# A change to a kernel

A Trainium2 kernel in Tile. Each change is traced through the code before it is run; then its result is given, and at the end why.

## The inputs

From the reference program:

~~~python
D_MODEL = 1024
BATCH = 1
SEQ = 256
DEPTH = 2
D_FF = 2816
CONV_K = 4
SSM_EXPAND = 2
SSM_INNER = SSM_EXPAND * D_MODEL
SSM_HEAD_DIM = 64
SSM_HEADS = SSM_INNER // SSM_HEAD_DIM
SSM_GROUPS = 4
SSM_STATE = 128
SSM_CONV_DIM = SSM_INNER + 2 * SSM_GROUPS * SSM_STATE
SSM_CHUNK = 128
DN_HEADS = 8
DN_HEAD_K = 128
DN_HEAD_V = 128
DN_K_DIM = DN_HEADS * DN_HEAD_K
DN_V_DIM = DN_HEADS * DN_HEAD_V
DN_CONV_DIM = 2 * DN_K_DIM + DN_V_DIM
DN_CHUNK = 64
IN_SPLIT_SIZES = (SSM_INNER, SSM_CONV_DIM, SSM_HEADS,
                  DN_CONV_DIM, DN_V_DIM, DN_HEADS, DN_HEADS,
                  D_MODEL, D_MODEL)
IN_DIM = sum(IN_SPLIT_SIZES)
EPS = 1e-6
kernel_name = "hybrid_ssd_gdn_macaron_trunk"
_drawn_inputs = setup_inputs
def setup_inputs(seed: int = 0) -> dict:
    key = jax.random.key(seed)
    k = jax.random.split(key, 23)
    f32 = jnp.float32
    def dense(kk, shape, fan_in):
        return jax.random.normal(kk, shape, f32) * fan_in ** -0.5
    def gain(kk, shape):
        return 1.0 + 0.02 * jax.random.normal(kk, shape, f32)
    def dt_bias(kk, shape):
        u = jax.random.uniform(kk, shape, f32)
        dt = jnp.exp(u * (math.log(0.1) - math.log(1e-3)) + math.log(1e-3))
        return dt + jnp.log(-jnp.expm1(-dt))
    def a_log(kk, shape):
        return jnp.log(jax.random.uniform(kk, shape, f32, 1.0, 16.0))
    L = DEPTH
    return {
        "x": jax.random.normal(k[0], (BATCH, SEQ, D_MODEL), f32),
        "ffn1_norm": gain(k[1], (L, D_MODEL)),
        "ffn1_w_in": dense(k[2], (L, D_MODEL, 2 * D_FF), D_MODEL),
        "ffn1_w_out": dense(k[3], (L, D_FF, D_MODEL), D_FF),
        "mix_norm": gain(k[4], (L, D_MODEL)),
        "w_in": dense(k[5], (L, D_MODEL, IN_DIM), D_MODEL),
        "ssm_conv_w": dense(k[6], (L, CONV_K, SSM_CONV_DIM), CONV_K),
        "ssm_conv_b": 0.02 * jax.random.normal(k[7], (L, SSM_CONV_DIM), f32),
        "ssm_dt_bias": dt_bias(k[8], (L, SSM_HEADS)),
        "ssm_a_log": a_log(k[9], (L, SSM_HEADS)),
        "ssm_d": 1.0 + 0.1 * jax.random.normal(k[10], (L, SSM_HEADS), f32),
        "ssm_norm": gain(k[11], (L, SSM_INNER)),
        "ssm_w_branch": dense(k[12], (L, SSM_INNER, D_MODEL), SSM_INNER),
        "dn_conv_w": dense(k[13], (L, CONV_K, DN_CONV_DIM), CONV_K),
        "dn_dt_bias": dt_bias(k[14], (L, DN_HEADS)),
        "dn_a_log": a_log(k[15], (L, DN_HEADS)),
        "dn_norm": gain(k[16], (L, DN_HEAD_V)),
        "dn_w_branch": dense(k[17], (L, DN_V_DIM, D_MODEL), DN_V_DIM),
        "w_out": dense(k[18], (L, D_MODEL, D_MODEL), D_MODEL),
        "ffn2_norm": gain(k[19], (L, D_MODEL)),
        "ffn2_w_in": dense(k[20], (L, D_MODEL, 2 * D_FF), D_MODEL),
        "ffn2_w_out": dense(k[21], (L, D_FF, D_MODEL), D_FF),
        "final_norm": gain(k[22], (D_MODEL,)),
    }
def setup_inputs(seed=0):
    import zlib
    import numpy as np
    out = dict(_drawn_inputs(seed))
    spreads = {}
    factors = {'ffn1_norm': 3.879,
     'ssm_conv_b': 2.948,
     'ssm_norm': 17.561,
     'dn_norm': 29.208,
     'ffn2_norm': 5.748,
     'final_norm': 7.957}
    for name, (base, spread) in spreads.items():
        noise = np.random.default_rng([zlib.crc32(name.encode()), seed]).standard_normal(out[name].shape)
        drawn = base * np.exp(spread * noise) if base else spread * noise
        out[name] = __import__('jax').numpy.asarray(drawn.astype(out[name].dtype))
    for name, factor in factors.items():
        out[name] = (out[name] * factor).astype(out[name].dtype)
    return out
~~~

## The kernel

This version passes the check below. Parts that the changes do not touch are left out, as marked.

~~~python
from contextlib import ExitStack
import concourse.bass as bass
import concourse.tile as tile
from concourse import mybir
from concourse._compat import with_exitstack
F32 = mybir.dt.float32
F32R = mybir.dt.float32r
I32 = mybir.dt.int32
AF = mybir.ActivationFunctionType
ALU = mybir.AluOpType
AX = mybir.AxisListType
PSUM = bass.MemoryType.PSUM
DRAM = bass.MemoryType.DRAM
P = 128
D = 1024
S = 256
DEPTH = 2
FF = 2816
EPS = 1e-6
KT = D // P
FC = FF // 256
GS = 4
LPW = 48 * 5 + 16 + 1
RPW = 112
CW = 7 * P
PRI = 400
NRAW = 5
NSPL = 5
START = 2
PLACES = 6 * [40]
TURN = (17, 19)
FFN = "f" + 8 * "c" + "A" + 4 * "c" + "A" + 4 * "c" + "A" + 2 * "c" + "A" + 2 * "c" + "BdBBBddddd"
PAIRS = [(1, 2), (3, 4), (5, 6), (7, 8)]
DIRECT = [0, 1, 18, 19, 20, 21]
ORDER = """
# ... lines 36 to 40 left out
def trunk_kernel(ctx, tc, x, wst, wsm, norms, lpar, rpar, cst, out):
    nc = tc.nc
    V, A, G, PE = nc.vector, nc.scalar, nc.gpsimd, nc.tensor
    cpool = ctx.enter_context(tc.tile_pool(name="cpool", bufs=1))
    wpool = ctx.enter_context(tc.tile_pool(name="wpool", bufs=1))
    slots = ctx.enter_context(tc.tile_pool(name="slots", bufs=1))
    s2 = ctx.enter_context(tc.tile_pool(name="s2", bufs=9))
    sm = ctx.enter_context(tc.tile_pool(name="sm", bufs=1))
    accp = ctx.enter_context(tc.tile_pool(name="accp", bufs=4, space=PSUM))
    trp = ctx.enter_context(tc.tile_pool(name="trp", bufs=4, space=PSUM))
    dram = ctx.enter_context(tc.tile_pool(name="dram", bufs=2, space=DRAM))
    def act(o, i, func=AF.Copy, **kw):
        return A.activation(out=o, in_=i, func=func, **kw)
    def tt(o, a, b, op):
        return V.tensor_tensor(out=o, in0=a, in1=b, op=op)
    def stt(o, a, s, b, op0, op1):
        return V.scalar_tensor_tensor(out=o, in0=a, scalar=s, in1=b, op0=op0, op1=op1)
    def ts(o, a, s1, op0, sc2=None, op1=None):
        if op1 is None:
            return V.tensor_scalar(out=o, in0=a, scalar1=s1, scalar2=None, op0=op0)
        return V.tensor_scalar(out=o, in0=a, scalar1=s1, scalar2=sc2, op0=op0, op1=op1)
    def f(ap):
        return ap.bitcast(F32)
    def tmp2(name):
        return s2.tile([P, 512], F32, tag="s2", name=name)
    def trb(name):
        return trp.tile([P, 512], F32, tag="tr", name=name)
    def accb(name):
        return accp.tile([P, 512], F32, tag="acc", name=name)
    def small(shape, name, bufs=2):
        return sm.tile(shape, F32, tag=name, name=name, bufs=bufs)
# ... lines 72 to 74 left out
    def plan_plain(j, n):
        for i in range(j, j + n):
            stream.append(("w", i))
            plan.append(("d", [len(stream) - 1], len(stream)))
        return j + n
# ... lines 80 to 117 left out
    n_forms = len(plan)
    state = {"loaded": 0, "prepped": 0, "taken": 0, "last": None, "hold": False, "behind": {}, "late": {}, "first": 0, "turns": {}, "first_chunk": False, "cap": n_forms}
    raws, halves = {}, {}
    def tile_of(i):
        return wst[i // 2, :, (i % 2) * 1024 :][:, 0:1024]
    def add_to(r, i):
        G.dma_start(out=r[:], in_=tile_of(i), accum_op=ALU.add)
    def load(j):
        kind, i = stream[j][:2]
# ... lines 127 to 129 left out
        if kind == "y":
            r = slots.tile([P, 1024], F32, tag=f"y{state['first']}", name="wsum")
            state["first"] = (state["first"] + 1) % 4
        else:
            r = wpool.tile([P, 1024], F32, tag="wraw", name="wraw", bufs=NRAW)
        with ExitStack() as behind:
            if kind != "w":
                behind.enter_context(tc.issue_after(state["last"].ins))
            state["last"] = nc.sync.dma_start(r[:], tile_of(i))
        raws[j] = r
    def prep(i):
        kind, js, _ = plan[i]
        hi = wpool.tile([P, 1024], F32R, tag="whi", name="whi", bufs=NSPL)
        lo = wpool.tile([P, 1024], F32R, tag="wlo", name="wlo", bufs=NSPL)
        r = raws[js[0]]
        with ExitStack() as behind:
# ... lines 146 to 148 left out
            if kind in ("q1", "q2"):
                to, by = (raws[k][:] for k in js[1:])
                tt(to, to, by, ALU.add)
            if i in state["late"]:
                behind.enter_context(tc.issue_after(state["late"].pop(i).ins))
            tt(lo[:], r[:], f(hi[:]), ALU.subtract)
        if kind == "q0":
            tt(r[:], r[:], raws[js[2]][:], ALU.add)
# ... lines 157 to 161 left out
    def ahead(key, n, fn):
        while state[key] < n:
            fn(state[key])
            state[key] += 1
    def take():
        j = state["taken"]
        state["taken"] = j + 1
        ahead("loaded", limit[min(j + NSPL, n_forms) - 1], load)
        ahead("prepped", min(j + 1 if state["hold"] else j + NSPL, n_forms, state["cap"]), prep)
        return halves.pop(j)
    def rsqrt(o, v, shape):
        state["pow"] = G.tensor_tensor(out=o, in0=v, in1=mhalf[:, 0:1].to_broadcast(shape), op=ALU.pow)
    def norm_vec(i):
        nw = cpool.tile([P, D], F32, tag="nw", name="nw")
        with tc.issue_after(state["last"].ins):
            nc.sync.dma_start(nw[:], norms[i].partition_broadcast(P))
        return [nw[:, n * 512 : (n + 1) * 512] for n in range(2)]
    h = cpool.tile([P, 2, D], F32, name="h")
    cs = cpool.tile([P, CW], F32, name="cs")
    row = slots.tile([1, D], F32, tag="y0", name="row")
    nc.scalar.dma_start(row[:], norms[0:1, :])
    nc.scalar.dma_start(cs[:, 0:P], cst[:, 0:P])
    for t in range(2):
        for n in range(2):
            nc.sync.dma_start(
                h[:, t, n * 512 : (n + 1) * 512], x[t * P : (t + 1) * P, n * 512 : (n + 1) * 512]
            )
    ahead("loaded", 4, load)
    nc.sync.dma_start(cs[:, P:CW], cst[:, P:CW])
    ident = cs[:, 0:P]
    U = cs[:, P : 2 * P]
    UU = cs[:, P : 3 * P]
    LIMN = cs[:, 3 * P : 3 * P + 64]
    LIMT = cs[:, 3 * P + 64 : 4 * P]
    SEL = [cs[:, 4 * P : 5 * P], cs[:, 5 * P : 6 * P]]
    LAST = cs[:, 6 * P : 7 * P]
    mhalf = cpool.tile([P, 1], F32, name="mhalf")
    V.memset(mhalf[:], -0.5)
    one = cpool.tile([1, P], F32, name="one")
# ... lines 201 to 204 left out
    Y = [cpool.tile([P, 512], F32, name=f"Y{i}") for i in range(2)]
    for y in Y:
        G.memset(y[:], 0.0)
    uW = cpool.tile([P, KT * 2 * S + 64], F32R, name="uW")
    uT = uTh = uTl = None
    places = list(PLACES)
    def place_input():
        nonlocal uT, uTh, uTl
        o = places.pop(0)
        uT = uW[:, o : o + KT * 2 * S].rearrange("p (k o t) -> p k o t", k=KT, o=2)
        uTh, uTl = uT[:, :, 0], uT[:, :, 1]
    def rstd_of(t):
        ss = small([P, 2], "ss")
        for n in range(2):
            junk = tmp2("junk")
            state["square"] = act(junk[:], h[:, t, n * 512 : (n + 1) * 512], AF.Square, scale=1.0 / 32.0, accum_out=ss[:, n : n + 1])
        z = small([P, 2], "zz")
        ts(z[:, 0:1], ss[:, 0:1], ss[:, 1:2], ALU.add, EPS, ALU.add)
        rsqrt(z[:, 1:2], z[:, 0:1], [P, 1])
        return z[:, 1:2]
    def rms_chain(t, nw):
        r = rstd_of(t)
        hns = []
        for n in range(2):
            hn = tmp2("hn")
            ins = stt(hn[:], h[:, t, n * 512 : (n + 1) * 512], r, nw[n], ALU.mult, ALU.mult)
            hns.append(hn)
        def turn(n):
            bank = trb("hnT")
            for k in range(4):
                PE.transpose(bank[:, k * P : (k + 1) * P], hns[n][:, k * P : (k + 1) * P], ident)
            oh = uTh[:, 4 * n : 4 * n + 4, t * P : (t + 1) * P]
            ol = uTl[:, 4 * n : 4 * n + 4, t * P : (t + 1) * P]
            bv = bank[:].rearrange("p (k t) -> p k t", k=4)
            return [act(oh, bv), tt(ol, bv, f(oh), ALU.subtract)]
        return ins, turn
    def norm_first(nw):
        place_input()
        with tc.high_priority(offset=PRI):
            _, turn0 = rms_chain(0, nw)
            ins, turn1 = rms_chain(1, nw)
            state["behind"][0], state["late"][0] = [state["square"].ins], ins
            ahead("prepped", 1, prep)
            with tc.issue_after(state["whi"].ins):
# ... lines 249 to 251 left out
        for i in range(1, 4):
            state["behind"][i] = [done[0].ins]
            state["late"][i] = done[1]
        state["turns"] = {8: (turn0, 1), 11: (turn1, 1)}
        state["first_chunk"] = True
    def norm_in(nw, add):
        place_input()
        for t in range(2):
# ... lines 260 to 273 left out
            else:
                state["behind"][n + 4] = (state["square"].ins, ins.ins)
                state["late"][n + 2] = added
                state["late"][n + 3] = ins
                state["turns"] = {i: (turn, n_) for n_, i in enumerate(TURN)}
                state["cap"] = n + 4
    def mm3(ps, lh, ll, rh, rl, start, stop):
        PE.matmul(ps, lh, rh, start=start, stop=False)
        PE.matmul(ps, lh, rl, start=False, stop=False)
        return PE.matmul(ps, ll, rh, start=False, stop=stop)
    def mm3w(ps, wh, wl, mh, ml, start, stop, cut=False):
        PE.matmul(ps, wh, mh, start=start, stop=False)
        if cut:
            PE.matmul(ps[:, :P], wh, ml[:, :P], start=False, stop=False)
            PE.matmul(ps[:, P:], wh, ml[:, P:], start=False, stop=False)
        else:
            PE.matmul(ps, wh, ml, start=False, stop=False)
        PE.matmul(ps, wl, mh, start=False, stop=stop)
    def tok_chunk(ps, ks):
# ... lines 293 to 298 left out
        for t, k0, (wh, wl) in order:
# ... lines 300 to 307 left out
            for j, (st, mv) in enumerate(three):
                ins = PE.matmul(ps[t][:], st, mv, start=k0 == 0 and j == 0, stop=k0 == KT - 2 and j == 5)
                if i in state["turns"]:
# ... lines 311 to 313 left out
                    if not state["turns"] and state["cap"] < n_forms:
                        state["late"][state["cap"]] = state["input"][1]
                        state["cap"] = n_forms
                i += 1
# ... lines 318 to 360 left out
    def residual(po, nw):
        def add(t):
            banks = [(po[t][n][:], n * 512) for n in range(2)]
            if nw is None and t == 1:
                banks.append((po[2][:, 0:256], 768))
            for bank, c0 in banks:
                hv = h[:, t, c0 : c0 + bank.shape[-1]]
                ins = stt(hv, bank, 0.5, hv, ALU.mult, ALU.add)
            return ins
        if nw is None:
            return add
        norm_in(nw, add)
    def close(po, stat, n_k, nw):
        out_chunks(po, stat, list(range(2)), n_k - 1, group=2)
        out_chunks(po, stat, list(range(2, n_k - NSPL)), n_k - 1)
        state["hold"] = True
        out_chunks(po, stat, list(range(n_k - NSPL, n_k)), n_k - 1, group=NSPL, split=nw is None)
        return residual(po, nw)
    def block_products(todo, begin, end):
        for bank, st, prs in todo:
            wh, wl = take()
            for i, p in enumerate(prs):
                sh, sl = st(p)
                c = slice(i * 512, (i + 1) * 512)
                mm3(bank[:], sh, sl, wh[:, c], wl[:, c], begin and i == 0, end and i == 1)
    def join(pb):
        hv = [[h[:, t, n * 512 : (n + 1) * 512] for n in range(2)] for t in range(2)]
        half, u2, u4, u3, u5 = (tmp2(n) for n in ("half", "u2", "u4", "u3", "u5"))
        def onto(o, u):
            G.dma_start(out=o, in_=u[:], accum_op=ALU.add)
        act(half[:], pb[1][:], scale=0.5)
        onto(hv[0][0], half)
        stt(u2[:], pb[6][:], 0.5, half[:], ALU.mult, ALU.add)
        stt(u4[:], pb[5][:], 0.5, u2[:], ALU.mult, ALU.subtract)
        onto(hv[0][1], u4)
        yield
        stt(u3[:], pb[7][:], 0.5, u2[:], ALU.mult, ALU.add)
        onto(hv[1][0], u3)
        stt(u5[:], pb[5][:], 0.5, u3[:], ALU.mult, ALU.subtract)
        onto(hv[1][1], u5)
        yield
# ... lines 402 to 423 left out
    def ffn(nxt):
        gh = [slots.tile([P, 8, S], F32R, tag=t_, name="gh") for t_ in ("sA", "sB", "sC")]
        gl = [slots.tile([P, 8, S], F32R, tag=t_, name="gl") for t_ in ("sD", "sE", "sF")]
        bsa = slots.tile([P, 2, 2, 3, P], F32R, tag="sG", name="bsa")
        bsb = slots.tile([P, 16, P], F32R, tag="sH", name="bsb")
        bsc = slots.tile([P, 4, 2, P], F32R, tag="sI", name="bsc")
        bsd = s2.tile([P, 2, 2, P], F32R, tag="s2", name="bsd")
        bsb3 = bsb[:, 0:12].rearrange("p (i o j) t -> p i o j t", i=2, o=2)
        bsb1 = bsb[:, 12:16].rearrange("p (i o) t -> p i o t", i=2)
        def sums(p, j):
            q, i = (p - 1) // 2, (p - 1) % 2
            if j < 3:
                b = (bsa[:], bsb3)[q % 2]
                return b[:, i, 0, j, :], b[:, i, 1, j, :]
            b = (bsc[:, 0:2], bsc[:, 2:4], bsb1, bsd[:])[q]
            return b[:, i, 0, :], b[:, i, 1, :]
        def block_sums(p, g2):
            sf = tmp2("sf")
            a11, a21, a12, a22 = (g2[:, j * P : (j + 1) * P] for j in range(4))
            s1, s2_, s3, s4 = (sf[:, j * P : (j + 1) * P] for j in range(4))
            tt(s1, a21, a22, ALU.subtract)
            tt(s3, a11, a21, ALU.subtract)
            tt(s2_, s1, a11, ALU.subtract)
            tt(s4, a12, s2_, ALU.add)
            q, i = (p - 1) // 2, (p - 1) % 2
# ... lines 449 to 452 left out
            act(h1, s4)
            tt(l3, s3v, f(h3), ALU.subtract)
            tt(l1, s4, f(h1), ALU.subtract)
        def split(k0, bv):
            oh = gh[k0 // 8][:, k0 % 8 : k0 % 8 + 2, :]
            ol = gl[k0 // 8][:, k0 % 8 : k0 % 8 + 2, :]
            act(oh, bv)
            tt(ol, bv, f(oh), ALU.subtract)
        def stat(k, t):
            return (gh[k // 8][:, k % 8, t * P : (t + 1) * P], gl[k // 8][:, k % 8, t * P : (t + 1) * P])
# ... lines 463 to 471 left out
        for c in range(FC - 1):
            g2 = tmp2("g2")
            for a in range(2):
                ps = accb("fc")
                chan_chunk(ps, cut or (c, a) == (1, 0))
                cut = False
                sg = s2.tile([P, S], F32, tag="ca", name="sg", bufs=2)
                act(sg[:], ps[:, 0:S], AF.Silu)
                tt(g2[:, a * S : (a + 1) * S], sg[:], ps[:, S : 2 * S], ALU.mult)
                todo = todo[1:]
                if c == 0 and a == 0:
                    bank = trb("gT")
                    for k in range(2):
                        for t in range(2):
                            PE.transpose(bank[:, k * S + t * P : k * S + (t + 1) * P], gt[t][:, k * P : (k + 1) * P], ident)
                    split(0, bank[:].rearrange("p (k t) -> p k t", k=2))
            split(2 * c + 2, g2[:].rearrange("p (k t) -> p k t", k=2))
            if c + 1 <= PAIRS[-1][-1]:
                block_sums(c + 1, g2)
            if todo[0] == "A":
                if not pb:
                    pb.update({i: trb(f"p{i}") for i in (1, 6, 5, 7)})
                four = [
                    (pb[1], lambda p: stat(2 * p, 0), PAIRS[n]),
                    (pb[5], lambda p: sums(p, 0), PAIRS[n]),
                    (pb[7], lambda p: sums(p, 2), PAIRS[n]),
                    (pb[6], lambda p: sums(p, 1), PAIRS[n]),
                ]
                block_products(four, n == 0, n == len(PAIRS) - 1)
                todo, cut = todo[1:], True
                n += 1
        po = [[accb("o"), accb("o")] for _ in range(2)]
        return close_blocks(po, stat, sums, pb, nxt)
    def mixer(l, nxt):
        with tc.issue_after(state["last"].ins):
            wsr = slots.tile([P, KT, 48], F32, tag="y3", name="wsr")
            nc.sync.dma_start(wsr[:], wsm[l])
            rp = cpool.tile([P, RPW], F32, tag="rp", name="rp")
            nc.sync.dma_start(rp[:], rpar[l].partition_broadcast(P))
            lp = cpool.tile([P, LPW], F32, tag="lp", name="lp")
            nc.sync.dma_start(lp[:], lpar[l])
        nxt = norm_vec(nxt)
        snw = lp[:, 240:256]
        dnw = lp[:, 256:257]
        alog = rp[:, 40:80]
        dsk = rp[:, 80:112]
        yz = {}
        open_ = {}
        def tok_unit(key, part, done):
            if part != 1:
                open_[key] = [accb("t0"), accb("t1")]
            tok_chunk(open_[key], range(KT) if part is None else range(4 * part, 4 * part + 4))
            if part != 0:
                for t in range(2):
                    done(t, open_[key][t])
        def z_unit(g, part):
            if part != 1:
                yz[g] = slots.tile([P, 2, 512], F32, tag=f"y{g}", name="yz")
            tok_unit(("z", g), part, lambda t, ps: act(yz[g][:, t, :], ps[:], AF.Silu))
        def conv(ps, ti, dest, bias):
            cp = lp[:, 5 * ti : 5 * ti + 5]
            ca = s2.tile([P, S], F32, tag="ca", name="ca", bufs=2)
            if bias:
                act(ca[:], ps, AF.Identity, scale=cp[:, 3:4], bias=cp[:, 4:5])
            else:
                act(ca[:], ps, AF.Copy, scale=cp[:, 3:4])
            for j in range(1, 4):
                stt(ca[:, j:], ps[:, : S - j], cp[:, 3 - j : 4 - j], ca[:, j:], ALU.mult, ALU.add)
            act(dest, ca[:].rearrange("p (c i) -> p c i", c=4), AF.Silu)
        z_unit(0, None)
        wsc = cpool.tile([P, KT, 2, 48], F32R, tag="wsc", name="wsc")
        with tc.issue_after(state["input"][0].ins), tc.issue_after(state["input"][1].ins):
            act(wsc[:, :, 0], wsr[:])
            tt(wsc[:, :, 1], wsr[:], f(wsc[:, :, 0]), ALU.subtract)
        la = small([P, 2, 40], "la", 1)
        sp = small([P, 2, 40], "sp", 1)
        ac = small([P, 2, 40], "ac", 1)
        dq = small([P, 2, 16], "dq", 1)
        pq = small([P, 2, 4, 4], "pq", 1)
        rows = sm.tile([40, 2, P], F32, tag="rows", name="rows", bufs=1)
        rdram = dram.tile([40, S], F32, tag="rdram", name="rdram")
        gbt = []
        def scalars():
            psm = trb("psm")
            for kt in range(KT):
                both = wsc[:, kt].rearrange("p o c -> p (o c)")
                if kt < KT - 1:
                    PE.matmul(psm[0:96, 0:S], both, uTh[:, kt, :], start=kt == 0, stop=False)
                PE.matmul(psm[0:48, 0:S], wsc[:, kt, 0], uTl[:, kt, :], start=False, stop=False)
                if kt == KT - 1:
                    PE.matmul(psm[0:96, 0:S], both, uTh[:, kt, :], start=False, stop=True)
            smT = s2.tile([96, S], F32, tag="s2", name="smT")
            act(smT[:], psm[0:96, 0:S])
            pst = trb("pst")
            for t in range(2):
                PE.transpose(pst[:, t * 96 : (t + 1) * 96], smT[:, t * P : (t + 1) * P], ident[0:96, 0:96])
            pv2 = pst[:, 0:192].rearrange("p (t o c) -> p t o c", t=2, o=2)
            pvs = small([P, 2, 48], "pvs", 1)
            pv = pvs[:]
            act(pv, pv2[:, :, 1])
            tt(pv, pv2[:, :, 0], pv, ALU.add)
            scr = s2.tile([P, 5, 2, 40], F32, tag="s2", name="scr")
            xb, ax, z, s_, q_ = (scr[:, i] for i in range(5))
            tt(xb, pv[:, :, 0:40], rp[:, None, 0:40].to_broadcast([P, 2, 40]), ALU.add)
            act(dq[:, :, 8:16], pv[:, :, 40:48], AF.Tanh, scale=0.5)
            ts(dq[:, :, 8:16], dq[:, :, 8:16], 0.5, ALU.mult, 0.5, ALU.add)
            ea = small([P, 40], "ea", 1)
            stt(ax, xb, -1.0, xb, ALU.mult, ALU.max)
            with tc.issue_after(act(z, ax, AF.Exp, scale=-1.0).ins):
                act(ea[:], alog, AF.Exp)
            ts(s_, z, 2.0, ALU.add)
            V.reciprocal(out=s_, in_=s_)
            tt(s_, s_, z, ALU.mult)
            tt(q_, s_, s_, ALU.mult)
            ts(z, q_, 1.0 / 15.0, ALU.mult)
            for d_ in (13.0, 11.0, 9.0, 7.0, 5.0, 3.0):
                stt(z, z, 1.0 / d_, q_, ALU.add, ALU.mult)
            stt(z, z, 1.0, s_, ALU.add, ALU.mult)
            ts(ax, xb, 0.0, ALU.max)
            stt(sp[:], z, 2.0, ax, ALU.mult, ALU.add)
            stt(la[:], sp[:], -1.0, ea[:, None, :].to_broadcast([P, 2, 40]), ALU.mult, ALU.mult)
            yield
            psr = trb("psr")
            for t in range(2):
                PE.matmul(psr[0:40, t * 256 : (t + 1) * 256], la[:, t, :], UU, start=True, stop=True)
            pr = psr[:].rearrange("p (t c) -> p t c", t=2)
            V.tensor_copy(rows[0:32], pr[0:32, :, 0:P])
            V.tensor_copy(rows[32:40], pr[32:40, :, P : 2 * P])
            nc.sync.dma_start(rdram[:], rows[:].rearrange("p t c -> p (t c)"))
            pac = trb("pac")
            for t in range(2):
                PE.transpose(pac[:, t * 40 : (t + 1) * 40], rows[:, t, :], ident[0:40, 0:40])
            V.tensor_copy(ac[:], pac[:, 0:80].rearrange("p (t c) -> p t c", t=2))
            V.tensor_copy(dq[:, :, 0:8], ac[:, :, 32:40])
            yield
            psp = trb("psp")
            for c in range(4):
                PE.matmul(psp[:, c * 16 : (c + 1) * 16], SEL[c % 2], dq[:, c // 2, :], start=True, stop=True)
            for a in range(2):
                V.tensor_copy(
                    pq[64 * a : 64 * a + 64].rearrange("p k h c -> p c k h"),
                    psp[64 * a : 64 * a + 64, 0:64].rearrange("p (c k h a) -> p c k h a", c=4, k=2, h=4)[:, :, :, :, a],
                )
        Gp = pq[:, 0]
        Bp = pq[:, 1]
        kP = slots.tile([P, 4, 4, 2, 64], F32, tag="sA", name="kP")
        qP = slots.tile([P, 4, 4, 2, 64], F32, tag="sB", name="qP")
        Q = slots.tile([P, 16, P], F32, tag="sC", name="Q")
        AT = slots.tile([P, 16, P], F32, tag="sD", name="AT")
        T = slots.tile([P, 16, P], F32, tag="sE", name="T")
        TT = slots.tile([P, 16, P], F32, tag="sF", name="TT")
        with tc.issue_after(state["pow"].ins):
            for z in (Q, AT, T, TT):
                G.memset(z[:], 0.0)
        dT = slots.tile([P, 16, 64], F32, tag="sI", name="dT")
        dN = slots.tile([P, 16, 64], F32, tag="y3", name="dN")
        kd = slots.tile([P, 3, 4, P], F32, tag="sG", name="kd")
        vb = slots.tile([P, 4, 4, P], F32, tag="sH", name="vb")
        eA = small([P, 32], "eA", 1)
        dE = small([P, 32], "dE", 1)
        egl = small([P, 8, 4], "egl", 1)
        eG = small([P, 4, 4], "eG", 1)
        c2 = small([P, 4, 4], "c2", 1)
        c3n = small([P, 4, 4], "c3n", 1)
        kq = small([P, 4, 4], "kq", 1)
        oe = small([P, 4, 4], "oe", 1)
        def masks():
            for hp in range(4):
                gb = s2.tile([P, 2, 4, 64], F32, tag="s2", name="gb")
                nc.sync.dma_start(
                    gb[:].rearrange("p a c i -> p (a c i)"),
                    rdram[32 + 2 * hp : 34 + 2 * hp].rearrange("a b -> (a b)").partition_broadcast(P),
                )
                gbt.append(gb)
            for hp in range(4):
                hc = slice(4 * hp, 4 * hp + 4)
                for a in range(2):
                    rows_ = slice(64 * a, 64 * a + 64)
                    tt(
                        dT[rows_, hc], gbt[hp][rows_, a],
                        Gp[rows_, hp, :, None].to_broadcast([64, 4, 64]), ALU.subtract,
                    )
                    V.tensor_copy(egl[:, 2 * hp + a, :], gbt[hp][:, a, :, 63])
            for p0 in (0, 8):
                pr = slice(p0, p0 + 8)
                tt(dN[:, pr], dT[:, pr], LIMN[:, None, :].to_broadcast([P, 8, 64]), ALU.max)
                tt(dT[:, pr], dT[:, pr], LIMT[:, None, :].to_broadcast([P, 8, 64]), ALU.min)
                act(dN[:, pr], dN[:, pr], AF.Exp, scale=-1.0)
                act(dT[:, pr], dT[:, pr], AF.Exp)
            act(egl[:], egl[:], AF.Exp)
            lb = trb("lb")
            PE.matmul(lb[:, 0:32], LAST, ac[:, 0, 0:32], start=True, stop=True)
            tt(dE[:], lb[:, 0:32], ac[:, 0, 0:32], ALU.subtract)
            act(dE[:], dE[:], AF.Exp)
            act(eA[:], ac[:, 1, 0:32], AF.Exp)
            act(eG[:], Gp, AF.Exp)
        def turned(src, hp):
            bank = trb("turned")
            for c in range(4):
                PE.transpose(bank[:, c * P : (c + 1) * P], src[:, hp, c].rearrange("p a i -> p (a i)"), ident)
            nb = small([P, 4], "nb")
            junk = tmp2("x2")
            for c in range(4):
                sl = slice(c * P, (c + 1) * P)
                act(junk[:, sl], bank[:, sl], AF.Square, accum_out=nb[:, c : c + 1])
            return bank, nb
        def own(bank, x, y, hp):
            for c in range(4):
                for a in range(2):
                    PE.matmul(
                        bank[64 * a : 64 * a + 64, c * 64 : (c + 1) * 64], x[:, hp, c, a, :], y[:, hp, c, a, :],
                        start=True, stop=True,
                    )
        qev = {}
        def k_unit(hp):
# ... lines 687 to 690 left out
            def rest():
                ktb, nb = turned(kP, hp)
                ts(kq[:, hp], nb[:], EPS, ALU.add)
                c1 = small([P, 4], "c1")
                V.reciprocal(out=c1[:], in_=kq[:, hp])
                tt(c1[:], c1[:], Bp[:, hp], ALU.mult)
                stt(c3n[:, hp], c1[:], -1.0, eG[:, hp], ALU.mult, ALU.mult)
                kkb = trb("kkb")
                own(kkb, kP, kP, hp)
                kk = s2.tile([P, 4, 64], F32, tag="s2", name="kk")
# ... lines 701 to 711 left out
        def q_unit(hp):
# ... lines 713 to 716 left out
            def rest():
                _, nb = turned(qP, hp)
                ts(oe[:, hp], nb[:], EPS, ALU.add, EPS * 128.0, ALU.mult)
                qkb = trb("qkb")
                own(qkb, kP, qP, hp)
                for a in range(2):
                    rows_ = slice(64 * a, 64 * a + 64)
                    qk = qkb[rows_, 0:256].rearrange("p (c i) -> p c i", c=4)
                    tt(AT[rows_, 4 * hp : 4 * hp + 4, rows_], dT[rows_, 4 * hp : 4 * hp + 4], qk, ALU.mult)
                yield
            return rest()
        def v_unit(hp):
            ps = accb("vv")
            chan_chunk(ps, hp == 2)
            vP = s2.tile([P, 4, 2, 64], F32, tag="s2", name="vP")
            for a in range(2):
                conv(ps[:, a * S : (a + 1) * S], 16 + 2 * hp + a, vP[:, :, a, :], False)
            def rest():
                vtb = trb("vtb")
                for c in range(4):
                    PE.transpose(vtb[:, c * P : (c + 1) * P], vP[:, c].rearrange("p a i -> p (a i)"), ident)
                for c in range(4):
                    act(vb[:, c, hp, :], vtb[:, c * P : (c + 1) * P], scale=c2[:, hp, c : c + 1])
                yield
            return rest()
        def invert():
            dq1 = dram.tile([P, 16, 16], F32, tag="dq1", name="dq1")
            dq2 = dram.tile([P, 2, 16, 16], F32, tag="dq2", name="dq2")
            for b in range(8):
                r0 = 16 * b
                nc.sync.dma_start(dq1[r0 : r0 + 16].rearrange("pr r s -> r pr s"), Q[r0 : r0 + 16, :, r0 : r0 + 16])
            X = s2.tile([P, 16, 16], F32, tag="s2", name="X")
            X2 = s2.tile([P, 2, 16, 16], F32, tag="s2", name="X2")
            with tc.issue_after(qev["ins"].ins):
                V.memset(X2[:], 0.0)
                V.memset(X2[:].rearrange("p a r s -> p (a r s)")[:, 0:256:17], 1.0)
            nc.sync.dma_start(X[:], dq1[:])
            yield
            Tl = X2[:, 0]
            tp = small([P, 64], "tp", 1)
            for c in range(15):
                n, m = 15 - c, c + 1
                t_ = tp[:, : n * m].rearrange("p (a b) -> p a b", a=n)
                tt(t_, X[:, c + 1 :, c : c + 1].to_broadcast([P, n, m]), Tl[:, c : c + 1, 0:m].to_broadcast([P, n, m]), ALU.mult)
                tt(Tl[:, c + 1 :, 0:m], Tl[:, c + 1 :, 0:m], t_, ALU.subtract)
            V.tensor_copy(X2[:, 1].rearrange("p r s -> p s r"), X2[:, 0])
            nc.sync.dma_start(dq2[:], X2[:])
            for b in range(8):
                r0 = 16 * b
                nc.sync.dma_start(T[r0 : r0 + 16, :, r0 : r0 + 16], dq2[r0 : r0 + 16, 0].rearrange("pr r s -> r pr s"))
                nc.sync.dma_start(TT[r0 : r0 + 16, :, r0 : r0 + 16], dq2[r0 : r0 + 16, 1].rearrange("pr r s -> r pr s"))
            yield
            def half_mm(bank, i, lhsT, rhs, w=64):
                for r in (0, 64):
                    PE.matmul(bank[r : r + 64, i * w : (i + 1) * w], lhsT[:, r : r + 64], rhs, start=True, stop=True)
# ... lines 772 to 800 left out
            for half in range(2):
# ... lines 802 to 818 left out
                yield
        so4 = small([P, 4, 4], "so4", 1)
        def recur():
            St = slots.tile([P, 2, 4, P], F32, tag="sI", name="St")
            for c in range(4):
                if c > 0:
# ... lines 825 to 835 left out
                    for hp in range(4):
                        stt(
                            rh[:, hp * P : (hp + 1) * P], ksb[:, hp * P : (hp + 1) * P], c3n[:, hp, c : c + 1],
                            vb[:, c, hp, :], ALU.mult, ALU.add,
# ... lines 840 to 851 left out
                yield
                if c < 3:
                    sbk = [trb("sb0"), trb("sb1")]
                    for hp in range(4):
                        for a in range(2):
                            PE.matmul(
                                sbk[a][:, hp * P : (hp + 1) * P],
                                kd[64 * a : 64 * a + 64, c, hp, :], vn[64 * a : 64 * a + 64, hp * P : (hp + 1) * P],
                                start=True, stop=True,
                            )
                    for a in range(2):
                        if c == 0:
                            act(St[:, a].rearrange("p h d -> p (h d)"), sbk[a][:])
                        else:
                            for hp in range(4):
                                sv = sbk[a][:, hp * P : (hp + 1) * P]
                                stt(St[:, a, hp, :], St[:, a, hp, :], egl[:, 2 * hp + a, c : c + 1], sv, ALU.mult, ALU.add)
                ob = trb("ob")
                for hp in range(4):
                    PE.matmul(ob[:, hp * P : (hp + 1) * P], AT[:, 4 * hp + c, :], vn[:, hp * P : (hp + 1) * P], start=True, stop=True)
                ov = vb[:, c].rearrange("p h d -> p (h d)")
                if c > 0:
                    tt(ov, ob[:], os_[:], ALU.add)
                else:
                    act(ov, ob[:])
                o2 = tmp2("o2")
                act(o2[:], ov, AF.Square)
                so = small([P, 4], "so")
                V.tensor_reduce(out=so[:], in_=o2[:].rearrange("p (h d) -> p h d", h=4), axis=AX.X, op=ALU.add)
                stt(so[:], so[:], 1.0 / 128.0, oe[:, :, c], ALU.mult, ALU.add)
                rsqrt(so4[:, c], so[:], [P, 4])
                yield
                tt(vb[:, c], vb[:, c], so4[:, c, :, None].to_broadcast([P, 4, P]), ALU.mult)
        def drain(g):
            for _ in g:
                pass
        def zd_unit(hp):
            ps = accb("zd")
            chan_chunk(ps)
            act(late["zdT"][:, 2 * hp : 2 * hp + 2, :].rearrange("p h t -> p (h t)"), ps[:], AF.Silu)
        def bc_unit(i, dst):
            ps = accb("bc")
            chan_chunk(ps)
            for a in range(2):
                conv(ps[:, a * S : (a + 1) * S], 24 + 2 * i + a, dst[:, 2 * i + a].rearrange("p (c i) -> p c i", c=4), True)
        late = {}
        def bcm(i):
            if "BC" not in late:
                late["BC"] = slots.tile([P, 8, S], F32, tag="sC", name="BC")
            bc_unit(i, late["BC"])
        def zdm(i):
            if "zdT" not in late:
                late["zdT"] = slots.tile([P, 8, S], F32, tag="sE", name="zdT")
            zd_unit(i)
        def ssd_pre():
            BT, CT = late["BC"][:, 0:4], late["BC"][:, 4:8]
            cbt = slots.tile([P, 3 * GS, P], F32, tag="sF", name="cbt")
            late["cbx"] = cbx = cbt[:, 2 * GS :]
            late["cbm"] = cbm = cbt[:, : 2 * GS].rearrange("p (g t) l -> p g t l", g=GS)
            for g in range(GS):
                cbb = trb("cbb")
                PE.matmul(cbb[:, 0 : 2 * P], BT[:, g, 0:P], CT[:, g, :], start=True, stop=True)
                PE.matmul(cbb[:, 2 * P : 3 * P], BT[:, g, P : 2 * P], CT[:, g, P : 2 * P], start=True, stop=True)
                tt(
                    cbm[:, g],
                    cbb[:].rearrange("p (t o l) -> p t o l", t=2, o=2)[:, :, 0, :],
                    U[:, None, :].to_broadcast([P, 2, P]),
                    ALU.mult,
                )
                act(cbx[:, g], cbb[:, P : 2 * P])
            yield
        xsT = {}
        decs = {}
        def decay(g):
            dc = slots.tile([P, 8, 2, P], F32, tag=("sA", "sB")[g % 2], name="dc")
            nc.sync.dma_start(
                dc[:].rearrange("p h t l -> p (h t l)"),
                rdram[8 * g : 8 * g + 8].rearrange("a b -> (a b)").partition_broadcast(P),
            )
            tt(
                dc[:], dc[:],
                ac[:, :, 8 * g : 8 * g + 8].rearrange("p t h -> p h t")[:, :, :, None].to_broadcast([P, 8, 2, P]),
                ALU.subtract,
            )
            dv = dc[:].rearrange("p h t l -> p (h t l)")
            ts(dv, dv, 0.0, ALU.min)
            act(dv, dv, AF.Exp)
            tt(dc[:], dc[:], late["cbm"][:, g, None].to_broadcast([P, 8, 2, P]), ALU.mult)
            decs[g] = dc
        def xs_unit(g, i):
            if i == 0:
                xsT[g] = slots.tile([P, 4, S], F32, tag=("sG", "sI")[g % 2], name="xsT")
            ps = accb("xs")
            chan_chunk(ps, (g, i) == (2, 0))
            for a in range(2):
                conv(
                    ps[:, a * S : (a + 1) * S], 32 + 4 * g + 2 * i + a,
                    xsT[g][:, 2 * i + a].rearrange("p (c i) -> p c i", c=4), True,
                )
        def ssd(g):
            dc = decs[g]
            hs = slice(8 * g, 8 * g + 8)
            def bc8(ap):
                return ap[:, :, None].to_broadcast([P, 8, 64])
            def v8(ap):
                return ap.rearrange("p (h d) -> p h d", h=8)
            xd, xt = [], []
            for t in range(2):
                xb_ = trb("xsb")
                for k in range(4):
                    PE.transpose(xb_[:, k * P : (k + 1) * P], xsT[g][:, k, t * P : (t + 1) * P], ident)
                d1 = tmp2("xD")
                d2 = tmp2("xdt")
                tt(v8(d1[:]), v8(xb_[:]), bc8(dsk[:, hs]), ALU.mult)
                tt(v8(d2[:]), v8(xb_[:]), bc8(sp[:, t, hs]), ALU.mult)
                xd.append(d1)
                xt.append(d2)
            xe = tmp2("xe")
            tt(v8(xe[:]), v8(xt[0][:]), bc8(dE[:, hs]), ALU.mult)
            yield
            for t in range(2):
                yb = trb("ydb")
                for hh in range(8):
                    for r in (0, 64):
                        PE.matmul(
                            yb[r : r + 64, hh * 64 : (hh + 1) * 64], dc[:, hh, t, r : r + 64],
                            xt[t][:, hh * 64 : (hh + 1) * 64], start=True, stop=True,
                        )
                tt(xd[t][:], xd[t][:], yb[:], ALU.add)
            yob = trb("yob")
            PE.matmul(yob[:], late["cbx"][:, g, :], xe[:], start=True, stop=True)
            yo = tmp2("yo")
            tt(v8(yo[:]), v8(yob[:]), bc8(eA[:, hs]), ALU.mult)
            tt(xd[1][:], xd[1][:], yo[:], ALU.add)
            ss = small([P, 2], "sss")
            for t in range(2):
                yv = yz[g][:, t, :]
                tt(yv, yv, xd[t][:], ALU.mult)
                jk = tmp2("jk")
                act(jk[:], yv, AF.Square, accum_out=ss[:, t : t + 1])
            ts(ss[:], ss[:], 1.0 / 512.0, ALU.mult, EPS, ALU.add)
            rr = small([P, 2], "srr")
            rsqrt(rr[:], ss[:], [P, 2])
            for t in range(2):
                yv = yz[g][:, t, :]
                act(yv, yv, scale=rr[:, t : t + 1])
            yield
        tg = {}
        def gate(s_, n, part):
            if s_ not in tg:
                tg[s_] = slots.tile([P, 2, D], F32, tag=("sA", "sD")[s_], name="tg")
            v = tg[s_][:, :, n * 512 : (n + 1) * 512]
            tok_unit(("g", s_, n), part, lambda t, ps: act(v[:, t, :], ps[:], AF.Tanh, scale=0.5))
        brT = {}
        def dn_T(hp):
            bank = trb("oT")
            bv = bank[:].rearrange("p (a c i) -> p a c i", a=2, c=4)
            for c in range(4):
                PE.transpose(bv[:, :, c, :], vb[:, c, hp, :], ident)
            og = tmp2("og")
            stt(og[:], bank[:], dnw, late["zdT"][:, 2 * hp : 2 * hp + 2, :].rearrange("p h t -> p (h t)"), ALU.mult, ALU.mult)
            oh = s2.tile([P, 2, S], F32R, tag="s2", name="bh")
            ol = s2.tile([P, 2, S], F32R, tag="s2", name="bl")
            act(oh[:].rearrange("p a t -> p (a t)"), og[:])
            tt(ol[:].rearrange("p a t -> p (a t)"), og[:], f(oh[:]).rearrange("p a t -> p (a t)"), ALU.subtract)
            brT[("d", hp)] = (oh, ol)
        def ss_T(j):
# ... lines 1019 to 1024 left out
            oh = s2.tile([P, 2, S], F32R, tag="s2", name="bh")
            ol = s2.tile([P, 2, S], F32R, tag="s2", name="bl")
            for k in range(2):
                w = snw[:, 2 * j + k : 2 * j + k + 1]
                act(oh[:, k], bank[:, k * S : (k + 1) * S], scale=w)
                stt(ol[:, k], bank[:, k * S : (k + 1) * S], w, f(oh[:, k]), ALU.mult, ALU.subtract)
            brT[("s", j)] = (oh, ol)
        def branch(kind, n, mk, tail=1):
            ps = [[accb("b"), accb("b")] for _ in range(2)]
            held = {}
            def stat(k, t):
                oh, ol = held[k // 2]
                return oh[:, k % 2, t * P : (t + 1) * P], ol[:, k % 2, t * P : (t + 1) * P]
            made = 1
            for j0 in list(range(n - tail)) + [n - tail]:
                js = range(j0, j0 + (tail if j0 == n - tail else 1))
                while made < min(js[-1] + 2, n):
                    mk(made)
                    made += 1
# ... lines 1044 to 1047 left out
        def dn_branch():
            ps = branch("d", 4, dn_T)
            m = tg[1]
            for t in range(2):
                for n in range(2):
                    sl = slice(n * 512, (n + 1) * 512)
                    stt(m[:, t, sl], m[:, t, sl], 1.0, ps[t][n][:], ALU.add, ALU.mult)
        sc, inv, rc = scalars(), invert(), recur()
        units = {"k": k_unit, "q": q_unit, "v": v_unit}
# ... lines 1057 to 1101 left out
        mh = slots.tile([P, KT, S], F32R, tag="sE", name="mh")
        ml = slots.tile([P, KT, S], F32R, tag="sH", name="ml")
        def merge(t):
            for n in range(2):
                sl = slice(n * 512, (n + 1) * 512)
                mt = tmp2("mt")
                stt(mt[:], tg[0][:, t, sl], 1.0, ps[t][n][:], ALU.add, ALU.mult)
                tt(m[:, t, sl], m[:, t, sl], mt[:], ALU.add)
                bank = trb("mT")
# ... lines 1111 to 1115 left out
                act(oh, bv)
                tt(ol, bv, f(oh), ALU.subtract)
        for t in range(2):
            with tc.high_priority(offset=PRI):
                merge(t)
        po = [[accb("o"), accb("o")] for _ in range(2)]
        def stat(k, t):
            return mh[:, k, t * P : (t + 1) * P], ml[:, k, t * P : (t + 1) * P]
# ... lines 1124 to 1128 left out
        add = ffn(norm_vec(3 * l + 3) if l + 1 < DEPTH else None)
    nw = norm_vec(3 * DEPTH)
    for t in range(2):
        add(t)
        cuts = ((0, 512), (512, 1024)) if t == 0 else ((0, 512), (512, 768), (768, 1024))
        ss = small([P, 4], "ssf", 1) if t else small([P, 2], "ss")
        o = tmp2("fo"), tmp2("fo")
        for i, (c0, c1) in enumerate(cuts):
# ... lines 1137 to 1140 left out
            if i == 1 and t:
                tt(ss[:, 3:4], ss[:, 0:1], ss[:, 1:2], ALU.add)
        z = small([P, 2], "zz")
        ts(z[:, 0:1], ss[:, i : i + 1], ss[:, 3:4] if t else ss[:, 0:1], ALU.add, EPS, ALU.add)
        rsqrt(z[:, 1:2], z[:, 0:1], [P, 1])
        ts(o[0][:], o[0][:], z[:, 1:2], ALU.mult)
        act(o[1][:], o[1][:], scale=z[:, 1:2])
        nc.sync.dma_start(out[t * P : (t + 1) * P, 0:512], o[0][:])
        (nc.scalar if t else nc.sync).dma_start(out[t * P : (t + 1) * P, 512:1024], o[1][:])
def _layout(inp):
    import numpy as np
    f32 = np.float32
    def cols(w):
        n = w.shape[1] // 512
        a = w.reshape(2, 4, P, n, 512)
        return a.transpose(3, 0, 2, 1, 4).reshape(2 * n, P, 2048)
    def chans(w):
        n = w.shape[1] // 256
        return w.reshape(8, P, n, 256).transpose(2, 1, 0, 3).reshape(n, P, 2048)
    def rows(w):
        n = w.shape[0] // 256
        return w.reshape(n, 2, P, 1024).transpose(0, 2, 1, 3).reshape(n, P, 2048)
    def blocks(w):
        a = w.reshape(2 * FC, P, 2, 512)
        out, direct, prs = [], list(DIRECT), list(PAIRS)
        for kind in FFN:
            if kind == "d":
                out.append(a[direct.pop(0)].reshape(P, 1024))
            elif kind == "A":
                two = prs.pop(0)
                for r, c in ((0, 0), (0, 1), (1, 1), (1, 0)):
                    out.append(np.concatenate([a[2 * p + r, :, c] for p in two], axis=1))
        return np.stack(out).reshape(FC, 2, P, 1024).transpose(0, 2, 1, 3).reshape(FC, P, 2048)
    wst, wsm, lpar, rpar, norms = [], [], [], [], []
    for l in range(DEPTH):
        def ffn(wi, wo):
            gate, up = wi[:, :FF], wi[:, FF:]
            wst.append(cols(np.concatenate([gate[:, :256], up[:, :256]], axis=1)))
            both = np.stack([gate[:, 256:].reshape(D, -1, P), up[:, 256:].reshape(D, -1, P)], axis=2)
            wst.append(chans(both.reshape(D, -1)))
            wst.append(blocks(wo))
# ... lines 1182 to 1203 left out
        cw = np.zeros((48, P, 5), f32)
        dc = inp["dn_conv_w"][l]
        sc = inp["ssm_conv_w"][l]
        sb = inp["ssm_conv_b"][l]
        order = [(dc, 1024, 8, None), (dc, 0, 8, None), (dc, 2048, 8, None), (sc, 2048, 8, sb), (sc, 0, 16, sb)]
        i = 0
        for cwt, c0, n, bias in order:
            for j in range(n):
                sl = slice(c0 + j * P, c0 + (j + 1) * P)
                cw[i, :, :4] = cwt[:, sl].T
                if bias is not None:
                    cw[i, :, 4] = bias[sl]
                i += 1
        lpar.append(
# ... lines 1218 to 1230 left out
    U = (i[:, None] <= i[None, :]).astype(f32)
# ... lines 1232 to 1248 left out
def kernel(**inputs):
# ... lines 1250 to 1255 left out
    for name in ("x", "wst", "wsm", "norms", "lpar", "rpar", "cst"):
        a = np.ascontiguousarray(laid[name])
        arrays[f"in_{name}_dram"] = a
        args.append(nc.dram_tensor(f"in_{name}_dram", a.shape, mybir.dt.from_np(a.dtype), kind="ExternalInput").ap())
    args.append(nc.dram_tensor("out_dram", (S, D), F32, kind="ExternalOutput").ap())
# ... lines 1261 to 1265 left out
~~~

## The check

Each version is built for the chip and then run in the instruction-level simulator with its race detector on. The run must end, and the outputs must be finite and agree with the reference within bounds. A version can fail by a data race, a semaphore race, a deadlock, NaN or inf, wrong values, a read of memory that it has not written, or a refusal by the build. The simulator fills memory that was never written with NaN and refuses most reads of bytes that still belong to an earlier tile. Tile gives a tile its slot at its first write; tiles of one tag take their slots in the order in which the code first writes them, while other ready work may be reordered; a deadlock over slots is found when the kernel is built. The race detector takes semaphore waits and drains, with what follows from them, as order. Queue order serves between TensorE's matmuls and transposes, except in the row-tile case below; on another engine it does not order a compute instruction's write after an earlier compute instruction's read, whatever the distance. It also counts as data races, when nothing orders them, two engines on one PSUM bank and 32-partition quadrant, reads included; two matmuls from different row tiles of one tiling mode into one bank and quadrant; and two Pool instructions in which different Q7 cores both read or both write the same 16 partitions, the cores being counted from each operand's start partition. A wait on an engine's compute instruction covers its earlier compute instructions. Most reads of SBUF or PSUM bytes last written under another tensor's name are refused, padding included.

## Change 1, to the kernel above

~~~diff
--- before.py
+++ after.py
@@ -546,6 +546,7 @@
         la = small([P, 2, 40], "la", 1)
         sp = small([P, 2, 40], "sp", 1)
         ac = small([P, 2, 40], "ac", 1)
+        nac = small([P, 2, 40], "nac", 1)
         dq = small([P, 2, 16], "dq", 1)
         pq = small([P, 2, 4, 4], "pq", 1)
         rows = sm.tile([40, 2, P], F32, tag="rows", name="rows", bufs=1)
@@ -603,6 +604,7 @@
                 PE.transpose(pac[:, t * 40 : (t + 1) * 40], rows[:, t, :], ident[0:40, 0:40])
             V.tensor_copy(ac[:], pac[:, 0:80].rearrange("p (t c) -> p t c", t=2))
             V.tensor_copy(dq[:, :, 0:8], ac[:, :, 32:40])
+            ts(nac[:], ac[:], -1.0, ALU.mult)
             yield
             psp = trb("psp")
             for c in range(4):
@@ -924,17 +926,14 @@
         decs = {}
         def decay(g):
             dc = slots.tile([P, 8, 2, P], F32, tag=("sA", "sB")[g % 2], name="dc")
-            nc.sync.dma_start(
-                dc[:].rearrange("p h t l -> p (h t l)"),
-                rdram[8 * g : 8 * g + 8].rearrange("a b -> (a b)").partition_broadcast(P),
+            dv = dc[:].rearrange("p h t l -> p (h t l)")
+            G.tensor_copy(
+                dc[:], nac[:, :, 8 * g : 8 * g + 8].rearrange("p t h -> p h t")[:, :, :, None].to_broadcast([P, 8, 2, P])
             )
-            tt(
-                dc[:], dc[:],
-                ac[:, :, 8 * g : 8 * g + 8].rearrange("p t h -> p h t")[:, :, :, None].to_broadcast([P, 8, 2, P]),
-                ALU.subtract,
+            G.dma_start(
+                out=dv, in_=rdram[8 * g : 8 * g + 8].rearrange("a b -> (a b)").partition_broadcast(P), accum_op=ALU.add
             )
-            dv = dc[:].rearrange("p h t l -> p (h t l)")
-            ts(dv, dv, 0.0, ALU.min)
+            G.tensor_scalar(out=dv, in0=dv, scalar1=0.0, scalar2=None, op0=ALU.min)
             act(dv, dv, AF.Exp)
             tt(dc[:], dc[:], late["cbm"][:, g, None].to_broadcast([P, 8, 2, P]), ALU.mult)
             decs[g] = dc
~~~

### Trace

1. The diff, hunk by hunk.
 - Hunk 1 adds `nac = small([P, 2, 40], "nac", 1)`: pool `sm`, a new tag `nac`, one slot, 80 fp32 = 320 bytes per partition.
 - Hunk 2 adds `ts(nac[:], ac[:], -1.0, ALU.mult)` in `scalars()`, after the two copies that fill `ac` and `dq`, before the second `yield`.
 - Hunk 3 rewrites the head of `decay(g)`. `dc` (tag sA or sB, [P, 8, 2, 128] fp32, 8192 bytes) was loaded by a sync DMA from `rdram` and then had `ac` subtracted on VectorE. Now GpSimd broadcasts `nac` into `dc`, a GpSimd-issued accumulating DMA adds the `rdram` rows, and GpSimd does the min with 0. The Exp and the multiply by `cbm` stay.

2. Values. Before: dc[p, h, t, l] = rdram[8g+h, t*128+l] − ac[p, t, 8g+h]. Now: dc = −ac[p, t, 8g+h], then += rdram[8g+h, t*128+l]. In fp32, negation by a multiply with −1.0 is exact, and (−a)+b rounds as b−a does. For g=0, h=0, t=1, l=5 the copy reads nac[p,1,0] and the DMA adds flat element 0*256+133, which `p h t l -> p (h t l)` places at h=0, t=1, l=5. For g=3, h=7, t=1, l=127 the copy reads nac column 31 and the DMA reads row 31, element 255, flat 2047. Both agree with the earlier arithmetic.

3. Shapes of the copy. `nac[:, :, 8g:8g+8]` is [P,2,8]; rearranged to [P,8,2]; indexed `[:, :, :, None]` and broadcast to [P,8,2,128]. The steps are partition, h step 1, t step 40, l step 0: partition plus three free dims. The old `tt` had the very same view as an operand, and `dc[:]` is contiguous with three free dims. Is GpSimd entitled to a `tensor_copy` with a broadcast input? The Trainium skill's GPSIMD page lists `tensor_copy` among its operations, on SBUF; both operands here are SBUF. `rsqrt` already gives GpSimd a zero-step operand through `mhalf[:, 0:1].to_broadcast(shape)`, though in a `tensor_tensor`. Nothing in the shape is out of bounds: 8g+8 is at most 32, below 40.

4. The accumulating DMA. Is the issuer right? The Trainium skill's DMA page ties accumulation to SWDGE, that is, GpSimd; the code issues it from `G`. Both sides are fp32, so there is no cast. The destination is `dv`, 128 partitions by 2048 contiguous elements, each named once. The source repeats over partitions via `partition_broadcast(P)`, and that page allows a repeating source. Other accumulating DMAs in the kernel (`add_to`, `onto`) use the same `accum_op=ALU.add` form, with a DRAM source in `add_to` and an SBUF source in `onto`. The source view here is the one the removed sync load used.

5. That page's warning on accumulation: another DMA's write to the same bytes that lands between its read and write is lost, so the earlier DMA's semaphore is to be waited for. The copy writes `dc`, the DMA reads and writes `dc`, the min reads and writes it. Tile tracks RAW and WAW on a tile by its access history and emits the semaphores, across engine and DMA processors. Does `dv`, a rearranged view, still belong to the same tile? It is `dc[:].rearrange(...)`, and the old code relied on the same pair of views for the load and the subtraction. The accumulate has `dv` as its output, so an access that writes `dc` after the copy's write takes a WAW edge, and the min after it takes a RAW edge on the DMA. Closed by the tile tracking.

6. Moved definition of `dv`. It is now taken before the first write of `dc`. Does taking a view bind a slot? Slots are bound at the first write, which is now the `G.tensor_copy` rather than the sync DMA. A view is symbolic. `gl`, `gh` in `ffn` and `iota`-like views such as `xb, ax, z, s_, q_` of `scr` are also viewed before any write. The order of first writes in tag sA is unchanged in the code: kP, then dc for g=0, then dc for g=2, then `tg` or the next user, as before.

7. Waits removed with the sync DMA: its wait for the slot release of `kP`/`qP` or the previous dc, and its wait on the store to `rdram`. The first moves to the Pool copy, the second to the Pool-issued DMA, both as tracked dependencies; `rdram` is a pool tile written by `nc.sync.dma_start(rdram[:], ...)`. Could the Pool queue, blocked on a slot of sA, hold up something the release needs? The Pool queue carries `rsqrt` in `recur` (pow for `so4`), `add_to` and `onto`. The release of `kP` depends on `turned(kP, hp)`, `own(...)` in k_unit and q_unit, and the matmuls in `recur`; qP likewise; kd lies in sG. Those readers run on TensorE, with parts unprinted. For g=2 the release depends on `ssd(0)`'s matmuls with `dc`, and `rsqrt(rr[:])` in `ssd(0)` comes after those matmuls, not before. Tile schedules an instruction with slots allocated in a ready order, so a Pool copy waiting for a slot does not sit ahead of work that the slot needs unless a dependency or another order that Tile keeps puts it there. The driving sequence of `decay` calls is left out; the old VectorE/sync form needed the same slot at the same point.

8. Pool cores. The race check flags two Pool instructions that nothing orders and in which different Q7 cores both read or both write the same 16 partitions. All the operands, `nac`, `dc` and `dv`, start at partition 0 and span 128, so core k keeps 16k to 16k+15 in each. Input and output of the min agree too. The DMA is between them anyway, with semaphores.

9. GpSimd `tensor_scalar`: is it legal with `scalar2=None`, `op0=ALU.min`, in place? The operand is SBUF fp32. The Trainium skill does not list `tensor_scalar` on GpSimd in its common operations, but it gives cores that run ordinary elementwise work and times 1-input ops at about line rate. The kernel uses `G.tensor_tensor` with pow. The in-place form reads each element before its own write at identical addresses.

10. `nac` before its read. `ts(nac...)` writes all 80 columns from `ac`, fully written by `V.tensor_copy(ac[:], ...)`. The readers come in `decay`, which also needs `late["cbm"]`, set in `ssd_pre`. Is the second part of `scalars()` run before? The old `decay` read `ac` and `rdram`, both written in that same section before the same `yield`, so program order carries over. With one slot and layer 1's `nac`, the write waits for layer 0's readers. `masks` reads `ac` unaltered.

11. Space: growth is 320 bytes per partition, plus any padding; the total cannot be formed with the parts left out. One such DMA moves 8 KiB per partition, twice the size of `add_to`'s 4 KiB rows, modest.

12. Numerics: the exponent argument at l past the mask is clamped at 0 by the same min, so Exp stays at most 1; no inf. The last DMA rounding is fp32, as step 2 found.

13. Weighing: no fault was met. The riskiest new access is the accumulate DMA over `dc` between the Pool copy and the Pool min; it is closed by Tile's tracked dependencies on one tile (`out=dv`, where `dv = dc[:].rearrange(...)`). Lesser risks are the unprinted call order and space. The forecast is a pass.

Verdict before the run: it passes the check (chance of passing: 84 in 100).

### Result

The version passed the check.

## Why change 1 passed

A near version produced NaN or inf:

~~~text
NonfiniteError: dt.float32@dc_5197_set+1792:[[2048, 128], [1, 128]]_acted has 195 nonfinite elements, 1.190185546875%
~~~

From that version to this one:

~~~diff
--- before.py
+++ after.py
@@ -927,13 +927,14 @@
         def decay(g):
             dc = slots.tile([P, 8, 2, P], F32, tag=("sA", "sB")[g % 2], name="dc")
-            nc.sync.dma_start(
-                dc[:].rearrange("p h t l -> p (h t l)"),
-                rdram[8 * g : 8 * g + 8].rearrange("a b -> (a b)").partition_broadcast(P),
+            dv = dc[:].rearrange("p h t l -> p (h t l)")
+            G.tensor_copy(
+                dc[:], nac[:, :, 8 * g : 8 * g + 8].rearrange("p t h -> p h t")[:, :, :, None].to_broadcast([P, 8, 2, P])
             )
-            for hh in range(8):
-                for t in range(2):
-                    dv = dc[:, hh, t, :]
-                    act(dv, dv, AF.Exp, bias=nac[:, t, 8 * g + hh : 8 * g + hh + 1])
-            stt(dc[:], dc[:], 1.0, late["cbm"][:, g, None].to_broadcast([P, 8, 2, P]), ALU.min, ALU.mult)
+            G.dma_start(
+                out=dv, in_=rdram[8 * g : 8 * g + 8].rearrange("a b -> (a b)").partition_broadcast(P), accum_op=ALU.add
+            )
+            G.tensor_scalar(out=dv, in0=dv, scalar1=0.0, scalar2=None, op0=ALU.min)
+            act(dv, dv, AF.Exp)
+            tt(dc[:], dc[:], late["cbm"][:, g, None].to_broadcast([P, 8, 2, P]), ALU.mult)
             decs[g] = dc
         def xs_unit(g, i):
~~~

The place most easily broken is the Exp in `decay`. `dc` holds `rdram[8g+h, t*128+l]` minus `ac[p, t, 8g+h]`. `la` is a product with −1.0, so these running sums fall along the sequence. Entries with l before p are therefore positive, and can be large. `cbm`, built with `U` (`i[:, None] <= i[None, :]`), zeroes them only after the Exp.

`G.tensor_scalar(out=dv, in0=dv, scalar1=0.0, scalar2=None, op0=ALU.min)` stands before `act(dv, dv, AF.Exp)`, so every result is at most 1.

The near version ran Exp on each 128-column slice with `bias=nac[...]` and took `ALU.min` with 1.0 only afterwards, in `stt`. Its message names `dc` at offset 1792 = 7*256, which is hh = 7, t = 0, with the suffix `_acted`. There 195 of 128*128 = 16384 elements are nonfinite, the printed 1.190185546875%. The check refuses inf on the way, even if a later min would remove it.

The deciding rule is the check's finiteness rule, seen in the message. The order of copy, accumulating DMA and min rests on Tile tracking one tile's accesses; the Trainium skill ties an accumulating DMA to GpSimd and has another access of the same bytes wait for the earlier DMA's semaphore.

The trace in hindsight. The forecast was right. Step 12 decided it: the min with 0 stands before the Exp, so the result stays at most 1, and the near version's message shows what its absence costs. Step 5 closed the other real risk, the accumulate between the Pool copy and the Pool min. Steps 7 and 10 rested on the left-out call order of `decay`, step 11 on a space total that cannot be formed, and step 9 on the legality of GpSimd `tensor_scalar`, which no cited page lists. The pass settles these for the build and the simulator only; the chip was not run.

To carry over. When a clamp, a mask and an Exp are rearranged, check that the clamp still precedes the Exp on the entries that the mask later discards, because this check refuses an inf in an intermediate result too.
